# A change to a kernel

A Trainium2 kernel in raw Bass. Each change is traced through the code before it is run; then its result is given, and at the end why.

## The inputs

From the reference program:

~~~python
D_MODEL = 1024
BATCH = 1
SEQ = 512
DEPTH = 1
HEAD_DIM = 64
N_MOBA_HEADS = 6
N_FOX_HEADS = 6
CONV_CH = 256
MOBA_W = N_MOBA_HEADS * HEAD_DIM
FOX_W = N_FOX_HEADS * HEAD_DIM
MIX_W = MOBA_W + FOX_W + CONV_CH
SPLIT_SIZES = [MOBA_W, MOBA_W, MOBA_W, FOX_W, FOX_W, FOX_W, N_FOX_HEADS, CONV_CH, CONV_CH, CONV_CH]
IN_W = int(sum(SPLIT_SIZES))
SPLIT_IDX = [int(v) for v in np.cumsum(SPLIT_SIZES)[:-1]]
MOBA_BLOCK = 256
MOBA_TOPK = 3
MOBA_Q_CHUNK = 32
FOX_Q_BLOCK = 128
CONV_WIDTH = 3
REL_BUCKETS = 32
REL_MAX_DIST = 128
D_FF = -(-8 * D_MODEL // (3 * 256)) * 256
RMS_EPS = 1e-6
kernel_name = "hybrid_moba_fox_shortconv_block"
_drawn_inputs = setup_inputs
def setup_inputs(seed: int = 0) -> dict:
    key = jax.random.key(seed)
    ks = jax.random.split(key, 14)
    f32 = jnp.float32
    nrm = lambda k, shape, s: (jax.random.normal(k, shape, f32) * s).astype(f32)
    return {
        "x": nrm(ks[0], (BATCH, SEQ, D_MODEL), 1.0),
        "w_in": nrm(ks[1], (DEPTH, D_MODEL, IN_W), D_MODEL ** -0.5),
        "b_f": 2.0 + nrm(ks[2], (DEPTH, N_FOX_HEADS), 0.1),
        "conv_w": nrm(ks[3], (DEPTH, CONV_WIDTH, CONV_CH), CONV_WIDTH ** -0.5),
        "w_out": nrm(ks[4], (DEPTH, MIX_W, D_MODEL), MIX_W ** -0.5),
        "rel_bias": nrm(ks[5], (REL_BUCKETS, N_MOBA_HEADS), 0.5),
        "g_pre_mix": 1.0 + nrm(ks[6], (DEPTH, D_MODEL), 0.05),
        "g_post_mix": 1.0 + nrm(ks[7], (DEPTH, D_MODEL), 0.05),
        "g_pre_ffn": 1.0 + nrm(ks[8], (DEPTH, D_MODEL), 0.05),
        "g_post_ffn": 1.0 + nrm(ks[9], (DEPTH, D_MODEL), 0.05),
        "w_gate": nrm(ks[10], (DEPTH, D_MODEL, D_FF), D_MODEL ** -0.5),
        "w_up": nrm(ks[11], (DEPTH, D_MODEL, D_FF), D_MODEL ** -0.5),
        "w_down": nrm(ks[12], (DEPTH, D_FF, D_MODEL), D_FF ** -0.5),
    }
def setup_inputs(seed=0):
    import zlib
    import numpy as np
    out = dict(_drawn_inputs(seed))
    spreads = {}
    factors = {'b_f': 18.787}
    for name, (base, spread) in spreads.items():
        noise = np.random.default_rng([zlib.crc32(name.encode()), seed]).standard_normal(out[name].shape)
        drawn = base * np.exp(spread * noise) if base else spread * noise
        out[name] = __import__('jax').numpy.asarray(drawn.astype(out[name].dtype))
    for name, factor in factors.items():
        out[name] = (out[name] * factor).astype(out[name].dtype)
    return out
~~~

## The kernel

This version passes the check below. Parts that the changes do not touch are left out, as marked.

~~~python
from contextlib import ExitStack
import concourse.bass as bass
from concourse import mybir
ALU = mybir.AluOpType
ACT = mybir.ActivationFunctionType
F32 = mybir.dt.float32
F32R = mybir.dt.float32r
BF16 = mybir.dt.bfloat16
P = 128
SEQ = 512
D = 1024
TT = SEQ // P
KT = D // P
DH = 64
N_MOBA = 6
N_FOX = 6
PAIRS = (N_MOBA + N_FOX) // 2
MOBA_PAIRS = N_MOBA // 2
CONV_CH = 256
D_FF = 2816
FT = D_FF // P
MOBA_W = N_MOBA * DH
FOX_W = N_FOX * DH
EPS = 1e-6
SCALE = DH ** -0.5
MASKED = -1.0e30
BUCKETS = 32
REL = 640
U_WOUT = 24
U_GU = U_WOUT + KT
U_DOWN = U_GU + 2 * FT
WOUT_ORDER = [6, 0, 1, 2, 3, 4, 7, 5]
RAW = 4
LOOP_DOWN = 16
LAST = FT - LOOP_DOWN
PROJ = (0, 1)
SBANK = (2, 3)
TBANK = (4, 5)
OBANK = 6
VTBANK = 7
MIX_BANKS = (2, 0, 2, 0)
GU_BANKS = ((6, 7), (2, 3))
DOWN_BANKS = (0, 4, 6, 2)
STEPS = 8 * PAIRS
def group(p, j):
    return j if p == 0 else 4 + 3 * (p - 1) + j
F_GROUP = 3
CONV_GROUP = group(PAIRS, 0)
GROUPS = CONV_GROUP + 6
def unit_group(u):
    return group(u // 3, u % 3)
def has_hi(G):
    return G != F_GROUP and G < CONV_GROUP and (G if G < 3 else G - 4) % 3 != 2
def finished(g):
    if g < 0:
        return []
    p, s = divmod(g, 8)
    if p < PAIRS - 1:
        return [group(p + 1, j) for j in range(3) if (8 * j + 7) // 3 == s]
    if p == PAIRS - 1:
        return [CONV_GROUP + m for m in range(6) if (8 * m + 7) // 6 == s]
    return []
def splits_at(g):
    if g < 0:
        return []
    p, s = divmod(g, 8)
    if p < PAIRS - 1:
        ahead = {0: 3 * p + 5, 4: 3 * p + 6, 5: 3 * p + 7}
    else:
        ahead = dict(zip((0, 1, 2, 3, 4, 6, 7, 8), range(3 * PAIRS + 2, U_WOUT + 4)))
        s = g - 8 * (PAIRS - 1)
    return [ahead[s]] if s in ahead else []
def hybrid_block(nc, x, w_in_units, w_f, b_f, conv_w, w_out, rel_bias, bucket_onehot, g_pre_mix, g_post_mix,
                 g_pre_ffn, g_post_ffn, w_gate_units, w_up_units, w_down, out):
    rel_rows = nc.dram_tensor("rel_rows", (N_MOBA, REL), F32, kind="Internal")
    cum_rows = nc.dram_tensor("cum_rows", (N_FOX, SEQ), F32, kind="Internal")
    with ExitStack() as ctx:
        def sem(name):
            return ctx.enter_context(nc.semaphore(name))
        base = (nc.sbuf_base + 63) // 64 * 64
        KB = 1024
        def at(name, offset, shape, dt=F32):
            return nc.alloc_sbuf_tensor_at(name, shape, dt, offset=base + offset)
        o = 0
        x_sb = at("x_sb", o, [P, TT, D]); o += 16 * KB
# ... lines 86 to 88 left out
        lact_hi = at("lact_hi", o + 8 * KB, [P, LAST, SEQ], F32R)
        lact_lo = at("lact_lo", o + 20 * KB, [P, LAST, SEQ], F32R); o += 32 * KB
# ... lines 91 to 93 left out
        last_hi = [at(f"last_hi{n}", last_at[n], [P, KT, P], F32R) for n in range(4)]
        last_lo = [at(f"last_lo{n}", last_at[n] + 4 * KB, [P, KT, P], F32R) for n in range(4)]
# ... lines 96 to 99 left out
        w_hi = [at(f"w_hi{n}", o + 8 * KB * n, [P, KT, P], F32R) for n in range(4)]
        w_lo = [at(f"w_lo{n}", o + 8 * KB * n + 4 * KB, [P, KT, P], F32R) for n in range(4)]; o += 32 * KB
# ... lines 102 to 112 left out
        q_hl, q_lh, k_hl = [None] * 2, [None] * 2, [None] * 2
# ... lines 114 to 123 left out
        bias = at("bias", a + 62 * KB, [P, 2, 2, SEQ])
        ext_hi = [at(f"ext_hi{n}", a + 8 * KB * n, [P, KT, P], F32R) for n in range(4)]
        ext_lo = [at(f"ext_lo{n}", a + 8 * KB * n + 4 * KB, [P, KT, P], F32R) for n in range(4)]
# ... lines 127 to 137 left out
        g_post_ffn_b = at("g_post_ffn_b", a + 64 * KB, [P, D])
        ff_y = at("ff_y", a, [P, TT, D])
        ff_sq = at("ff_sq", a + 16 * KB, [P, D])
# ... lines 141 to 147 left out
        wf_hi = at("wf_hi", o, [P, KT, N_FOX], F32R); o += 192
        wf_lo = at("wf_lo", o, [P, KT, N_FOX], F32R); o += 192
        eps = at("eps", o, [P, 1]); o += 32
        bf_c = at("bf_c", o, [N_FOX, 1]); o += 32
        relb = at("relb", o, [BUCKETS + 1, N_MOBA]); o += 32
        sumsq = at("sumsq", o, [P, 4, TT]); o += 64
        std = at("std", o, [P, 4, TT]); o += 64
        rstd = at("rstd", o, [P, 4, TT]); o += 64
        neg_max = at("neg_max", o, [P, STEPS]); o += 192
        row_sum = at("row_sum", o, [P, STEPS]); o += 192
        row_inv = at("row_inv", o, [P, STEPS]); o += 192
        assert base + o <= nc.sbuf_usable_end, (base + o, nc.sbuf_usable_end)
        onehot = at("onehot", a + 62 * KB, [BUCKETS + 1, REL])
        rel_row = at("rel_row", a + 65 * KB, [N_MOBA, REL])
# ... lines 162 to 166 left out
        bank = ctx.enter_context(nc.psum_tensor("bank", [P, 8, SEQ], F32))
# ... lines 168 to 173 left out
        rel_out = sem("rel_out")
# ... lines 175 to 177 left out
        out_done = sem("out_done")
        consts_done = sem("consts_done")
        after_set = sem("after_set")
        rel_done = sem("rel_done")
        rel_copied = sem("rel_copied")
        sq_done = sem("sq_done")
        std_done = sem("std_done")
# ... lines 185 to 190 left out
        lo_done = sem("lo_done")
        wf_hi_done = sem("wf_hi_done")
        wf_lo_done = sem("wf_lo_done")
        proj_done = sem("proj_done")
        proj_hi = sem("proj_hi")
        proj_read = sem("proj_read")
        swapped = sem("swapped")
        vT_done = sem("vT_done")
        v_hi_done = sem("v_hi_done")
        v_lo_done = sem("v_lo_done")
        f_z_done = sem("f_z_done")
        f_log_done = sem("f_log_done")
        f_cum_done = sem("f_cum_done")
# ... lines 204 to 211 left out
        pv_done = sem("pv_done")
# ... lines 213 to 216 left out
        conv_lo = sem("conv_lo")
        mix_unit_used = sem("mix_unit_used")
# ... lines 219 to 227 left out
        silu_done = sem("silu_done")
        act_done = sem("act_done")
        act_hi_done = sem("act_hi_done")
        act_lo_done = sem("act_lo_done")
        down_done = sem("down_done")
        down_tile = sem("down_tile")
        ff_normed = sem("ff_normed")
        y_done = sem("y_done")
        SQ1, SQ2, SQ3, SQ4 = range(4)
        def norm_no(n, t):
            return {SQ1: t + 1, SQ2: TT + 2 * t + 1, SQ3: TT + 2 * t + 2, SQ4: 3 * TT + t + 1}[n]
        def split_slot(u):
            if U_WOUT + 4 <= u < U_GU:
                return ext_hi[u - U_WOUT - 4], ext_lo[u - U_WOUT - 4]
            if U_GU <= u < U_GU + 2:
                return fst_hi[u - U_GU], fst_lo[u - U_GU]
            if u >= U_DOWN + LOOP_DOWN:
                return last_hi[u - U_DOWN - LOOP_DOWN], last_lo[u - U_DOWN - LOOP_DOWN]
            return w_hi[u % 4], w_lo[u % 4]
        block = ctx.enter_context(nc.Block())
        @block.sync
        def _(sp):
            def load(u, src, free_value=None):
                if free_value is not None:
                    sp.wait_ge(lo_done, free_value)
                sp.dma_start(raw[u % RAW][:, :, :], src).then_inc(raw_in[u % RAW], 16)
            def unit(w, n):
                return w[n].rearrange("p (k n) -> p k n", n=P)
            def rows(w, k):
                return w[P * k:P * (k + 1), :].rearrange("p (k n) -> p k n", n=P)
            for t in range(TT):
                sp.dma_start(x_sb[:, t, :], x[P * t:P * (t + 1), :]).then_inc(x_in[t], 16)
            load(0, unit(w_in_units, 0))
            sp.dma_start(g_mix_c[:, :], g_pre_mix).then_inc(small_in, 16)
            sp.dma_start(bf_c[:, :], b_f).then_inc(small_in, 16)
            sp.dma_start(conv_w_c[:, :, :], conv_w).then_inc(small_in, 16)
            load(1, unit(w_in_units, 1))
            load(2, unit(w_in_units, 2))
            sp.dma_start(relb[0:BUCKETS, :], rel_bias).then_inc(tables_in, 16)
            sp.dma_start(onehot[:, :], bucket_onehot).then_inc(tables_in, 16)
            sp.dma_start(wf_raw[:, :, :], w_f).then_inc(wf_in, 16)
            for u in range(3, U_WOUT):
                load(u, unit(w_in_units, u), u - RAW + 1 if u >= RAW else None)
            for n, k in enumerate(WOUT_ORDER):
                load(U_WOUT + n, rows(w_out, k), U_WOUT + n - RAW + 1)
            with sp.Fori(0, FT // 2) as i:
                for j in range(4):
                    w = (w_gate_units, w_up_units)[j % 2]
                    load(U_GU + j, w[bass.ds(i * 2 + j // 2, 1)].rearrange("o p (k n) -> (o p) k n", n=P),
                         i * 4 + (U_GU + j - RAW + 1))
            with sp.Fori(0, LOOP_DOWN // 4) as i:
                for j in range(4):
                    load(U_DOWN + j, w_down[bass.ds(i * (4 * P) + P * j, P), :].rearrange("p (k n) -> p k n", n=P),
                         i * 4 + (U_DOWN + j - RAW + 1))
            for f in range(LOOP_DOWN, FT):
                load(U_DOWN + f, rows(w_down, f), U_DOWN + f - RAW + 1)
            for t in range(TT):
                sp.wait_ge(y_done, t + 1)
                sp.dma_start(out[P * t:P * (t + 1), :], ff_y[:, t, :]).then_inc(out_done, 16)
            sp.wait_ge(out_done, 16 * TT)
        @block.gpsimd
        def _(pool):
            nc.gpsimd.memset(eps[:, :], EPS).then_inc(consts_done, 1)
            nc.gpsimd.memset(ident[:, :], 1.0).then_inc(consts_done, 1)
            nc.gpsimd.memset(ident_b[:, :], 1.0).then_inc(consts_done, 1)
            nc.gpsimd.memset(mask_b[:, :], 0.0).then_inc(consts_done, 1)
            pool.wait_ge(consts_done, 4)
            for m in (ident, ident_b):
                nc.gpsimd.affine_select(out=m[:, :], in_=m[:, :], compare_op=ALU.is_equal, fill=0.0, base=0,
                                        pattern=[[-1, P]], channel_multiplier=1).then_inc(consts_done, 1)
            nc.gpsimd.affine_select(out=mask_b[:, :], in_=mask_b[:, :], compare_op=ALU.is_ge, fill=MASKED, base=0,
                                    pattern=[[-1, P]], channel_multiplier=1).then_inc(consts_done, 1)
            nc.gpsimd.memset(f_one[:, :], 1.0).then_inc(consts_done, 1)
            pool.wait_ge(sq_done, TT)
            for m in (v_hi[0], v_lo[0], v_hi[1], v_lo[1]):
                nc.gpsimd.memset(m[:, :, 1, :].bitcast(F32), 0.0).then_inc(consts_done, 1)
            pool.wait_ge(rel_copied, 2)
            pool.dma_start(rel_rows.ap(), rel_row[:, :]).then_inc(rel_out, 16)
            for p in range(PAIRS):
                s = p % 2
                if p == 0:
                    pool.wait_ge(rel_out, 16)
                if p == MOBA_PAIRS:
                    pool.wait_ge(cum_out, 16)
                if p >= 2:
                    pool.wait_ge(biased, 8 * (p - 1))
                for h in range(2):
                    if p < MOBA_PAIRS:
                        src = bass.AP(rel_rows, (2 * p + h) * REL, [[1, P], [1, SEQ]])
                    else:
                        src = bass.AP(cum_rows, (2 * (p - MOBA_PAIRS) + h) * SEQ, [[0, P], [1, SEQ]])
                    pool.dma_start(bias[:, s, h, :], src).then_inc(bias_in[s], 16)
                pool.wait_ge(proj_read, group(p, 0) + 1)
                if p == 0:
                    pool.wait_ge(consts_done, 12)
                for n in range(4):
                    h, to = divmod(n, 2)
                    if 4 * p + n:
                        pool.wait_ge(swapped, 4 * p + n)
                    nc.gpsimd.tensor_copy(q_lh[s][DH * to:DH * (to + 1), h, :],
                                          q_hl[s][DH - DH * to:P - DH * to, h, :]).then_inc(swapped, 1)
                if p == 0:
                    pool.wait_ge(f_cum_done, 1)
                    pool.dma_start(cum_rows.ap(), f_cum[:, :]).then_inc(cum_out, 16)
            pool.wait_ge(pv_done, 2 * PAIRS)
            pool.wait_ge(biased, STEPS)
            pool.dma_start(g_post_mix_b[:, :], g_post_mix.partition_broadcast(P)).then_inc(g_mix_in, 16)
            pool.dma_start(g_pre_ffn_b[:, :], g_pre_ffn.partition_broadcast(P)).then_inc(g_mix_in, 16)
            pool.wait_ge(sq_done, 3 * TT)
            pool.dma_start(g_post_ffn_b[:, :], g_post_ffn.partition_broadcast(P)).then_inc(g_ffn_in, 16)
        @block.scalar
        def _(act_e):
            def split(u, value=None):
                hi, _ = split_slot(u)
                v = u if value is None else value
                act_e.wait_ge(raw_in[u % RAW], 16 * (v // RAW + 1) if value is None else value)
                nc.scalar.copy(hi[:, :, :], raw[u % RAW][:, :, :]).then_inc(hi_done, 1)
            def sum_squares(n, t, src, junk):
                nc.scalar.activation(junk, src, ACT.Square, accum_out=sumsq[:, n, t:t + 1]).then_inc(sq_done, 1)
                act_e.wait_ge(sq_done, norm_no(n, t))
                nc.scalar.activation(std[:, n, t:t + 1], sumsq[:, n, t:t + 1], ACT.Sqrt, bias=eps[:, :],
                                     scale=1.0 / D).then_inc(std_done, 1)
# ... lines 350 to 379 left out
            def evac_v(p):
                act_e.wait_ge(vT_done, p + 1)
                if p >= 2:
                    act_e.wait_ge(pv_done, 2 * (p - 1))
                nc.scalar.copy(v_hi[p % 2][:, :, 0:3:2, :],
                               bank[:, VTBANK, :].rearrange("p (j h d) -> p j h d", j=TT, h=2)).then_inc(v_hi_done, 1)
            def evac_pT(g):
                i = g % 4
                act_e.wait_ge(t_done, g + 1)
                if g >= 4:
                    act_e.wait_ge(pv_done, g // 4)
                nc.scalar.copy(pT_hi[:, 0:i + 1, P * i:P * (i + 1)],
                               bank[:, TBANK[g % 2], 0:P * (i + 1)].rearrange("p (j q) -> p j q", q=P)
                               ).then_inc(pT_hi_done, 1)
            def evac_o(p):
                act_e.wait_ge(pv_done, 2 * p + 2)
                nc.scalar.copy(cat_hi[:, p, :], bank[:, OBANK, :]).then_inc(o_hi, 1)
            def forget_log():
                act_e.wait_ge(f_z_done, 2)
                nc.scalar.activation(f_abs[:, :], f_abs[:, :], ACT.Exp, scale=-1.0).then_inc(f_log_done, 1)
                act_e.wait_ge(f_log_done, 1)
                nc.scalar.activation(f_log[:, :], f_abs[:, :], ACT.Ln, bias=1.0).then_inc(f_log_done, 1)
# ... lines 402 to 406 left out
            for g in range(STEPS + 2):
# ... lines 408 to 411 left out
                        act_e.wait_ge(t_done, g - 1)
                    n = P * (g % 4 + 1)
                    nc.scalar.activation(probs[:, g % 2, 0:n], logits[:, g % 2, 0:n], ACT.Exp, scale=-1.0,
                                         bias=neg_max[:, g:g + 1], accum_out=row_sum[:, g:g + 1]
                                         ).then_inc(exp_done, 1)
                for u in splits_at(g):
                    if 4 <= u:
                        act_e.wait_ge(proj_done, unit_group(u - 4) + 1)
                    split(u)
                if g >= 1:
                    for G in finished(g - 1):
                        evac_hi(G)
                if p < PAIRS and s == 2:
                    evac_v(p)
# ... lines 426 to 429 left out
                if g >= 9 and (g - 9) % 8 == 1:
                    evac_o((g - 9) // 8)
                if g - 8 * (PAIRS - 1) in conv_hi_at:
                    c = conv_hi_at[g - 8 * (PAIRS - 1)]
                    act_e.wait_ge(proj_read, CONV_GROUP + 3 * c + 3)
                    nc.scalar.copy(cat_hi[:, 6 + c, :], conv_o[:, :]).then_inc(conv_hi, 1)
            act_e.wait_ge(pv_done, 2 * PAIRS - 2)
            split(U_WOUT + 4)
            act_e.wait_ge(t_done, STEPS)
            split(U_WOUT + 5)
            evac_o(PAIRS - 1)
            split(U_WOUT + 6)
            split(U_WOUT + 7)
            split(U_GU)
            split(U_GU + 1)
            def evac_h2(t):
                for b in range(2):
                    act_e.wait_ge(h2T_done, 2 * t + b + 1)
                    nc.scalar.copy(hn_hi[:, 4 * b:4 * b + 4, P * t:P * (t + 1)],
                                   bank[:, TBANK[b], :].rearrange("p (k q) -> p k q", q=P)).then_inc(h2_hi, 1)
            for t in range(TT):
                if t == TT - 1:
                    for n in range(2):
                        act_e.wait_ge(mix_unit_used, 3 + n)
                        split(U_GU + 2 + n)
                if t >= 1:
                    evac_h2(t - 1)
                act_e.wait_ge(mix_done, t + 1)
                b = MIX_BANKS[t]
                sum_squares(SQ2, t, bank[:, b:b + 2, :].rearrange("p a n -> p (a n)"), mix_sq[:, :])
# ... lines 460 to 462 left out
            def silu(f, par):
                act_e.wait_ge(gate_done, f + 1)
                if isinstance(f, int) and f == 0:
                    act_e.wait_ge(up_done, 1)
                if not isinstance(f, int) or f >= 2:
                    act_e.wait_ge(act_done, f - 1)
                nc.scalar.activation(silu_g[:, par, :], bank[:, GU_BANKS[par][0], :], ACT.Silu).then_inc(silu_done, 1)
            def split_gu(f, par):
                act_e.wait_ge(up_done, f + 1)
                for n in range(2):
                    u = U_GU + 4 + 2 * par + n
                    split(u, f * 8 + (16 * (u // RAW + 1) - 8 * par))
            def act_split(f, n):
                dst = act_hi[:, n, :] if n < 2 else lact_hi[:, n - 2, :]
                nc.scalar.copy(dst, act[:, f, :]).then_inc(act_hi_done, 1)
# ... lines 478 to 488 left out
            def down_turn(i, j):
                act_e.wait_ge(down_done, i * 4 + (j + 1))
                split(U_DOWN + 4 + j, i * 16 + 16 * ((U_DOWN + 4) // RAW + 1))
                if isinstance(i, int):
                    act_split(4 * i + j + 2, j % 2)
                else:
                    nc.scalar.copy(act_hi[:, j % 2, :], act[:, bass.ds(i * 4 + (j + 2), 1), :].rearrange(
                        "p o n -> p (o n)")).then_inc(act_hi_done, 1)
# ... lines 497 to 502 left out
                act_split(f + 2, n)
                split(U_DOWN + LOOP_DOWN + n)
            for n in range(LAST):
                act_split(LOOP_DOWN + n, 2 + n)
                if n + 2 < LAST:
                    split(U_DOWN + LOOP_DOWN + n + 2)
            for t in range(TT):
                act_e.wait_ge(down_tile, t + 1)
                b = DOWN_BANKS[t]
                sum_squares(SQ4, t, bank[:, b:b + 2, :].rearrange("p a n -> p (a n)"), ff_sq[:, :])
        @block.vector
        def _(dve):
            def split(u, value=None):
                hi, lo = split_slot(u)
                dve.wait_ge(hi_done, u + 1 if value is None else value)
                nc.vector.tensor_tensor(lo[:, :, :], raw[u % RAW][:, :, :], hi[:, :, :],
                                        ALU.subtract).then_inc(lo_done, 1)
            def inverse_std(n, t):
                dve.wait_ge(std_done, norm_no(n, t))
                nc.vector.reciprocal(rstd[:, n, t:t + 1], std[:, n, t:t + 1]).then_inc(rstd_done, 1)
                dve.wait_ge(rstd_done, norm_no(n, t))
            nc.vector.memset(relb[BUCKETS:BUCKETS + 1, :], MASKED).then_inc(after_set, 1)
# ... lines 525 to 588 left out
            def forget_z():
                dve.wait_ge(proj_done, F_GROUP + 1)
                nc.vector.tensor_scalar(f_z[:, :], bank[0:N_FOX, PROJ[F_GROUP % 2], :], bf_c[:, :], None, ALU.add
                                        ).then_inc(proj_read, 1)
                dve.wait_ge(proj_read, F_GROUP + 1)
                nc.vector.tensor_scalar(f_abs[:, :], f_z[:, :], -1.0, None, ALU.mult).then_inc(f_z_done, 1)
                dve.wait_ge(f_z_done, 1)
                nc.vector.tensor_tensor(f_abs[:, :], f_z[:, :], f_abs[:, :], ALU.max).then_inc(f_z_done, 1)
            def forget_cum():
                dve.wait_ge(f_log_done, 2)
                nc.vector.scalar_tensor_tensor(out=f_z[:, :], in0=f_z[:, :], scalar=0.0, in1=f_log[:, :],
                                               op0=ALU.min, op1=ALU.subtract).then_inc(f_z_done, 1)
                dve.wait_ge(f_z_done, 3)
                dve.wait_ge(consts_done, 8)
                nc.vector.tensor_tensor_scan(f_cum[:, :], f_one[:, :], f_z[:, :], 0.0, ALU.mult,
                                             ALU.subtract).then_inc(f_cum_done, 1)
            def evac_v(p):
                dve.wait_ge(v_hi_done, p + 1)
                nc.vector.tensor_tensor(v_lo[p % 2][:, :, 0:3:2, :],
                                        bank[:, VTBANK, :].rearrange("p (j h d) -> p j h d", j=TT, h=2),
                                        v_hi[p % 2][:, :, 0:3:2, :], ALU.subtract).then_inc(v_lo_done, 1)
            def evac_pT(g):
                i = g % 4
                dve.wait_ge(pT_hi_done, g + 1)
                nc.vector.tensor_tensor(pT_lo[:, 0:i + 1, P * i:P * (i + 1)],
                                        bank[:, TBANK[g % 2], 0:P * (i + 1)].rearrange("p (j q) -> p j q", q=P),
                                        pT_hi[:, 0:i + 1, P * i:P * (i + 1)], ALU.subtract).then_inc(pT_lo_done, 1)
            def evac_o(p):
                dve.wait_ge(o_hi, p + 1)
                nc.vector.tensor_tensor(cat_lo[:, p, :], bank[:, OBANK, :], cat_hi[:, p, :], ALU.subtract
                                        ).then_inc(o_lo, 1)
# ... lines 620 to 628 left out
            for g in range(STEPS + 2):
# ... lines 630 to 666 left out
                    evac_o((g - 9) // 8)
                if g - 8 * (PAIRS - 1) in conv_lo_at:
                    c = conv_lo_at[g - 8 * (PAIRS - 1)]
                    dve.wait_ge(conv_hi, c + 1)
                    nc.vector.tensor_tensor(cat_lo[:, 6 + c, :], conv_o[:, :], cat_hi[:, 6 + c, :], ALU.subtract
                                            ).then_inc(conv_lo, 1)
            split(U_WOUT + 4)
            split(U_WOUT + 5)
            evac_o(PAIRS - 1)
            for u in range(U_WOUT + 6, U_GU + 2):
                split(u)
            def evac_h2(t):
                for b in range(2):
                    dve.wait_ge(h2_hi, 2 * t + b + 1)
                    nc.vector.tensor_tensor(hn_lo[:, 4 * b:4 * b + 4, P * t:P * (t + 1)],
                                            bank[:, TBANK[b], :].rearrange("p (k q) -> p k q", q=P),
                                            hn_hi[:, 4 * b:4 * b + 4, P * t:P * (t + 1)], ALU.subtract
                                            ).then_inc(h2_lo, 1)
# ... lines 685 to 707 left out
            def gated(f, par):
                dve.wait_ge(silu_done, f + 1)
                dve.wait_ge(up_done, f + 1)
                dst = act[:, f, :] if isinstance(f, int) else \
                    act[:, bass.ds(f, 1), :].rearrange("p o n -> p (o n)")
                nc.vector.tensor_tensor(dst, bank[:, GU_BANKS[par][1], :], silu_g[:, par, :], ALU.mult
                                        ).then_inc(act_done, 1)
                for n in range(2):
                    split(U_GU + 4 + 2 * par + n, f * 2 + (U_GU + 4 + n + 1))
            def act_split(f, n, count):
                hi = act_hi[:, n, :] if n < 2 else lact_hi[:, n - 2, :]
                lo = act_lo[:, n, :] if n < 2 else lact_lo[:, n - 2, :]
                src = act[:, f, :] if isinstance(f, int) else act[:, bass.ds(f, 1), :].rearrange("p o n -> p (o n)")
                dve.wait_ge(act_hi_done, count)
                nc.vector.tensor_tensor(lo, src, hi, ALU.subtract).then_inc(act_lo_done, 1)
# ... lines 723 to 738 left out
            for n in range(LAST):
                act_split(LOOP_DOWN + n, 2 + n, LOOP_DOWN + n + 1)
                if n + 2 < LAST:
                    split(U_DOWN + LOOP_DOWN + n + 2)
            dve.wait_ge(g_ffn_in, 16)
            dve.wait_ge(act_lo_done, FT)
            for t in range(TT):
                inverse_std(SQ4, t)
                b = DOWN_BANKS[t]
                nc.vector.scalar_tensor_tensor(out=ff_y[:, t, :], in0=bank[:, b:b + 2, :].rearrange("p a n -> p (a n)"),
                                               scalar=rstd[:, SQ4, t:t + 1], in1=g_post_ffn_b[:, :], op0=ALU.mult,
                                               op1=ALU.mult).then_inc(ff_normed, 1)
                dve.wait_ge(ff_normed, t + 1)
                nc.vector.tensor_tensor(ff_y[:, t, :], ff_y[:, t, :], x_sb[:, t, :], ALU.add).then_inc(y_done, 1)
        @block.tensor
        def _(pe):
            def product(out_ap, st, mv, first, last, check=False):
                (sh, sl), (mh, ml) = st, mv
                nc.tensor.matmul(out_ap, sh, mh, start=first, stop=False, skip_group_check=check)
                nc.tensor.matmul(out_ap, sh, ml, start=False, stop=False, skip_group_check=check)
                return nc.tensor.matmul(out_ap, sl, mh, start=False, stop=last, skip_group_check=check)
            pe.wait_ge(consts_done, 5)
            for t in range(TT):
                pe.wait_ge(xn_done, t + 1)
# ... lines 763 to 773 left out
            def proj_step(G, u, k):
                if k == 0:
                    pe.wait_ge(lo_done, u + 1)
                    if G >= 2:
                        pe.wait_ge(proj_read, G - 1)
                hi, lo = w_hi[u % 4], w_lo[u % 4]
                mm = product(bank[:, PROJ[G % 2], :], (hi[:, k, :], lo[:, k, :]), (hn_hi[:, k, :], hn_lo[:, k, :]),
                             k == 0, k == KT - 1)
                if k == KT - 1:
                    mm.then_inc(proj_done, 1)
            def relative_rows():
                pe.wait_ge(tables_in, 32)
                pe.wait_ge(after_set, 1)
                nc.tensor.matmul(bank[0:N_MOBA, OBANK, :], relb[:, :], onehot[:, 0:SEQ], start=True, stop=True)
                nc.tensor.matmul(bank[0:N_MOBA, VTBANK, 0:REL - SEQ], relb[:, :], onehot[:, SEQ:REL], start=True,
                                 stop=True).then_inc(rel_done, 1)
# ... lines 790 to 799 left out
            for k in range(KT):
                mm = product(bank[0:P, PROJ[F_GROUP % 2], :][0:N_FOX], (wf_hi[:, k, :], wf_lo[:, k, :]),
                             (hn_hi[:, k, :], hn_lo[:, k, :]), k == 0, k == KT - 1)
            mm.then_inc(proj_done, 1)
            def logits_step(g):
                p, s = divmod(g, 8)
                h, i = divmod(s, 4)
                n = P * (i + 1)
                if s == 0:
                    pe.wait_ge(proj_read, group(p, 1) + 1)
                    pe.wait_ge(swapped, 4 * p + 4)
                if g >= 2:
                    pe.wait_ge(biased, g - 1)
                b = SBANK[g % 2]
                q = slice(P * i, P * (i + 1))
                k_ap = k_hl[p % 2][:, h, 0:n]
                nc.tensor.matmul(bank[:, b, 0:n], q_hl[p % 2][:, h, q], k_ap, start=True, stop=False,
# ... lines 817 to 824 left out
            def transpose_step(g):
                i = g % 4
                pe.wait_ge(normed, g + 1)
                if g >= 2:
                    pe.wait_ge(pT_lo_done, g - 1)
                for j in range(i + 1):
                    mm = nc.tensor.transpose(bank[:, TBANK[g % 2], P * j:P * (j + 1)],
                                             probs[:, g % 2, P * j:P * (j + 1)], ident[:, :])
                mm.then_inc(t_done, 1)
            def pv(head):
                p, h = divmod(head, 2)
                pe.wait_ge(pT_lo_done, 4 * head + 4)
                pe.wait_ge(v_lo_done, p + 1)
                if h == 0 and p >= 1:
                    pe.wait_ge(o_lo, p)
                for j in range(TT):
                    vh = v_hi[p % 2][:, j, h:h + 2, :].rearrange("p a d -> p (a d)")
                    vl = v_lo[p % 2][:, j, h:h + 2, :].rearrange("p a d -> p (a d)")
                    mm = product(bank[:, OBANK, P * j:SEQ], (vh, vl),
                                 (pT_hi[:, j, P * j:SEQ], pT_lo[:, j, P * j:SEQ]),
                                 h == 0 and j == 0, h == 1 and j == TT - 1, check=True)
                mm.then_inc(pv_done, 1)
            def v_tokens(p):
                pe.wait_ge(proj_read, group(p, 2) + 1)
                if p >= 1:
                    pe.wait_ge(v_lo_done, p)
                for j in range(TT):
                    mm = nc.tensor.transpose(bank[:, VTBANK, P * j:P * (j + 1)], vT[:, P * j:P * (j + 1)],
                                             ident[:, :])
                mm.then_inc(vT_done, 1)
            def mix_part(t, n):
                k = WOUT_ORDER[n]
                if t == 0:
                    pe.wait_ge(lo_done, U_WOUT + n + 1)
                    if k < PAIRS:
                        pe.wait_ge(o_lo, k + 1)
                    else:
                        pe.wait_ge(conv_lo, k - PAIRS + 1)
                hi, lo = split_slot(U_WOUT + n)
                for h in range(2):
                    c = slice(4 * h, 4 * h + 4)
                    mm = product(bank[:, MIX_BANKS[t] + h, :],
                                 (cat_hi[:, k, P * t:P * (t + 1)], cat_lo[:, k, P * t:P * (t + 1)]),
                                 (hi[:, c, :].rearrange("p k n -> p (k n)"), lo[:, c, :].rearrange("p k n -> p (k n)")),
                                 n == 0, n == KT - 1)
                if t == TT - 1 and n < 7:
                    mm.then_inc(mix_unit_used, 1)
                if n == KT - 1:
                    mm.then_inc(mix_done, 1)
# ... lines 874 to 897 left out
            def h2_tokens(t):
                pe.wait_ge(h2_done, t + 1)
                for b in range(2):
                    if t >= 1:
                        pe.wait_ge(h2_lo, 2 * t - 1 + b)
                    else:
                        pe.wait_ge(pT_lo_done, STEPS)
                    for k in range(4 * b, 4 * b + 4):
                        mm = nc.tensor.transpose(bank[:, TBANK[b], P * (k % 4):P * (k % 4 + 1)],
                                                 mix_y[:, t % 2, P * k:P * (k + 1)], ident[:, :])
                    mm.then_inc(h2T_done, 1)
            for t in range(1, TT):
                if t == 1:
                    pe.wait_ge(proj_read, GROUPS)
                else:
                    pe.wait_ge(mix_normed, t - 1)
                for n in range(KT):
                    mix_part(t, n)
                    if n == 5:
                        h2_tokens(t - 1)
            def ff_half(slot, b, tokens):
                for k in range(KT):
                    mm = product(bank[:, b, tokens], (slot[0][:, k, :], slot[1][:, k, :]),
                                 (hn_hi[:, k, tokens], hn_lo[:, k, tokens]), k == 0, k == KT - 1)
                return mm
            pe.wait_ge(lo_done, U_GU + 2)
            pe.wait_ge(h2_lo, 2 * (TT - 1))
            pe.wait_ge(o_lo, PAIRS)
            pe.wait_ge(v_lo_done, PAIRS)
            early, late, every = slice(0, SEQ - P), slice(SEQ - P, SEQ), slice(0, SEQ)
# ... lines 928 to 938 left out
            ff_half(g1, GU_BANKS[1][0], late).then_inc(gate_done, 1)
            pe.wait_ge(lo_done, U_GU + 4)
            ff_half(u1, GU_BANKS[1][1], every).then_inc(up_done, 1)
            with pe.Fori(1, FT // 2) as i:
                for par in range(2):
                    pe.wait_ge(lo_done, i * 4 + (U_GU + 2 * par + 2))
                    pe.wait_ge(act_done, i * 2 + (par - 1))
                    for n, done in enumerate((gate_done, up_done)):
                        s = 2 * par + n
                        ff_half((w_hi[s], w_lo[s]), GU_BANKS[par][n], every).then_inc(done, 1)
            def down(units, acts, t, first, last):
                for h in range(2):
                    c = slice(4 * h, 4 * h + 4)
                    mm = product(bank[:, DOWN_BANKS[t] + h, :],
                                 (acts[0][:, P * t:P * (t + 1)], acts[1][:, P * t:P * (t + 1)]),
                                 (units[0][:, c, :].rearrange("p k n -> p (k n)"),
                                  units[1][:, c, :].rearrange("p k n -> p (k n)")), first, last)
                return mm
            pe.wait_ge(mix_normed, TT)
            def down_turn(j, count, first):
                pe.wait_ge(act_lo_done, count)
                for t in range(TT):
                    if first and t >= 2:
                        pe.wait_ge(act_done, FT - TT + 1 + t)
                    mm = down((w_hi[j], w_lo[j]), (act_hi[:, j % 2, :], act_lo[:, j % 2, :]), t, first, False)
                mm.then_inc(down_done, 1)
            for j in range(4):
                pe.wait_ge(lo_done, U_DOWN + j + 1)
                down_turn(j, j + 1, j == 0)
            with pe.Fori(1, LOOP_DOWN // 4) as i:
                for j in range(4):
                    pe.wait_ge(lo_done, i * 4 + (U_DOWN + j + 1))
                    down_turn(j, i * 4 + (j + 1), False)
            for t in range(TT):
                for n in range(LAST):
                    if t == 0:
                        pe.wait_ge(lo_done, U_DOWN + LOOP_DOWN + n + 1)
                        pe.wait_ge(act_lo_done, LOOP_DOWN + n + 1)
                    mm = down((last_hi[n], last_lo[n]), (lact_hi[:, n, :], lact_lo[:, n, :]), t, False,
                              n == LAST - 1)
                mm.then_inc(down_tile, 1)
def bucket_table():
    import math
    import numpy as np
    dist = np.maximum(np.arange(REL) - (P - 1), 0)
    exact = BUCKETS // 2
    far = np.log(np.maximum(dist, 1).astype(np.float32) / np.float32(exact)) / np.float32(math.log(128 / exact))
    large = np.minimum(exact + (far * np.float32(BUCKETS - exact)).astype(np.int32), BUCKETS - 1)
    bucket = np.where(dist < exact, dist, large)
    bucket = np.where(np.arange(REL) < P - 1, BUCKETS, bucket)
    return (np.arange(BUCKETS + 1)[:, None] == bucket[None, :]).astype(np.float32)
def kernel(x, w_in, b_f, conv_w, w_out, rel_bias, g_pre_mix, g_post_mix, g_pre_ffn, g_post_ffn, w_gate, w_up,
# ... lines 991 to 994 left out
    def units(w):
        w = np.asarray(w)
        n = w.shape[1] // P
        return np.ascontiguousarray(w.reshape(KT, P, n, P).transpose(2, 1, 0, 3).reshape(n, P, KT * P))
# ... lines 999 to 1024 left out
    for name, a in arrays.items():
        a = np.ascontiguousarray(a)
        ins[f"in_{name}"] = a
        args.append(nc.dram_tensor(f"in_{name}", a.shape, mybir.dt.from_np(a.dtype), kind="ExternalInput").ap())
    out = nc.dram_tensor("out", (SEQ, D), F32, kind="ExternalOutput").ap()
# ... lines 1030 to 1033 left out
~~~

## The check

Each version is built for the chip and then run in the instruction-level simulator with its race detector on. The run must end, and the outputs must be finite and agree with the reference within bounds. A version can fail by a data race, a semaphore race, a deadlock, NaN or inf, wrong values, a read of memory that it has not written, or a refusal by the build. The simulator fills memory that was never written with NaN and refuses most reads of bytes that still belong to an earlier tile.

## Change 1, to the kernel above

~~~diff
--- before.py
+++ after.py
@@ -47,8 +47,14 @@
 F_GROUP = 3
 CONV_GROUP = group(PAIRS, 0)
 GROUPS = CONV_GROUP + 6
+WOUT_SLOT = (0, 1, "ext0", 2, 3, "ext1", "ext2", "ext3")
 def unit_group(u):
     return group(u // 3, u % 3)
+def slot_groups(u):
+    if u < U_WOUT:
+        return unit_group(u - 4) + 1
+    slot = WOUT_SLOT[u - U_WOUT]
+    return unit_group(U_WOUT - 4 + slot) + 1 if isinstance(slot, int) else 0
 def has_hi(G):
     return G != F_GROUP and G < CONV_GROUP and (G if G < 3 else G - 4) % 3 != 2
 def finished(g):
@@ -65,11 +71,9 @@
         return []
     p, s = divmod(g, 8)
     if p < PAIRS - 1:
-        ahead = {0: 3 * p + 5, 4: 3 * p + 6, 5: 3 * p + 7}
-    else:
-        ahead = dict(zip((0, 1, 2, 3, 4, 6, 7, 8), range(3 * PAIRS + 2, U_WOUT + 4)))
-        s = g - 8 * (PAIRS - 1)
-    return [ahead[s]] if s in ahead else []
+        return [u for at, u in ((0, 3 * p + 5), (4, 3 * p + 6), (5, 3 * p + 7)) if at == s]
+    s = g - 8 * (PAIRS - 1)
+    return [3 * PAIRS + 2 + n for n, at in enumerate((0, 1, 2, 3, 4, 6, 6, 7, 8)) if at == s]
 def hybrid_block(nc, x, w_in_units, w_f, b_f, conv_w, w_out, rel_bias, bucket_onehot, g_pre_mix, g_post_mix,
                  g_pre_ffn, g_post_ffn, w_gate_units, w_up_units, w_down, out):
     rel_rows = nc.dram_tensor("rel_rows", (N_MOBA, REL), F32, kind="Internal")
@@ -151,6 +155,8 @@
         bf_c = at("bf_c", o, [N_FOX, 1]); o += 32
         relb = at("relb", o, [BUCKETS + 1, N_MOBA]); o += 32
         sumsq = at("sumsq", o, [P, 4, TT]); o += 64
+        half_sum = at("half_sum", o, [P, 2]); o += 32
+        half_eps = at("half_eps", o, [P, 1]); o += 32
         std = at("std", o, [P, 4, TT]); o += 64
         rstd = at("rstd", o, [P, 4, TT]); o += 64
         neg_max = at("neg_max", o, [P, STEPS]); o += 192
@@ -194,7 +200,7 @@
         proj_done = sem("proj_done")
         proj_hi = sem("proj_hi")
         proj_read = sem("proj_read")
-        swapped = sem("swapped")
+        swapped = [sem(f"swapped{n}") for n in range(2)]
         vT_done = sem("vT_done")
         v_hi_done = sem("v_hi_done")
         v_lo_done = sem("v_lo_done")
@@ -231,14 +237,19 @@
         act_lo_done = sem("act_lo_done")
         down_done = sem("down_done")
         down_tile = sem("down_tile")
+        half_eps_done = sem("half_eps_done")
+        half_scaled = sem("half_scaled")
         ff_normed = sem("ff_normed")
         y_done = sem("y_done")
         SQ1, SQ2, SQ3, SQ4 = range(4)
         def norm_no(n, t):
             return {SQ1: t + 1, SQ2: TT + 2 * t + 1, SQ3: TT + 2 * t + 2, SQ4: 3 * TT + t + 1}[n]
         def split_slot(u):
-            if U_WOUT + 4 <= u < U_GU:
-                return ext_hi[u - U_WOUT - 4], ext_lo[u - U_WOUT - 4]
+            if U_WOUT <= u < U_GU:
+                slot = WOUT_SLOT[u - U_WOUT]
+                if isinstance(slot, int):
+                    return w_hi[slot], w_lo[slot]
+                return ext_hi[int(slot[3])], ext_lo[int(slot[3])]
             if U_GU <= u < U_GU + 2:
                 return fst_hi[u - U_GU], fst_lo[u - U_GU]
             if u >= U_DOWN + LOOP_DOWN:
@@ -281,10 +292,14 @@
                          i * 4 + (U_DOWN + j - RAW + 1))
             for f in range(LOOP_DOWN, FT):
                 load(U_DOWN + f, rows(w_down, f), U_DOWN + f - RAW + 1)
-            for t in range(TT):
+            for t in range(TT - 1):
                 sp.wait_ge(y_done, t + 1)
                 sp.dma_start(out[P * t:P * (t + 1), :], ff_y[:, t, :]).then_inc(out_done, 16)
-            sp.wait_ge(out_done, 16 * TT)
+            for h in range(2):
+                sp.wait_ge(y_done, TT + h)
+                sp.dma_start(out[P * (TT - 1):SEQ, SEQ * h:SEQ * (h + 1)], ff_y[:, TT - 1, SEQ * h:SEQ * (h + 1)]
+                             ).then_inc(out_done, 16)
+            sp.wait_ge(out_done, 16 * (TT + 1))
         @block.gpsimd
         def _(pool):
             nc.gpsimd.memset(eps[:, :], EPS).then_inc(consts_done, 1)
@@ -301,9 +316,13 @@
             pool.wait_ge(sq_done, TT)
             for m in (v_hi[0], v_lo[0], v_hi[1], v_lo[1]):
                 nc.gpsimd.memset(m[:, :, 1, :].bitcast(F32), 0.0).then_inc(consts_done, 1)
-            pool.wait_ge(rel_copied, 2)
-            pool.dma_start(rel_rows.ap(), rel_row[:, :]).then_inc(rel_out, 16)
-            for p in range(PAIRS):
+            def swap(p):
+                s = p % 2
+                pool.wait_ge(proj_hi, 2 * p + 1)
+                pool.dma_start(q_lh[s][DH:P, :, :], q_hl[s][0:DH, :, :]).then_inc(swapped[s], 16)
+                pool.wait_ge(proj_read, group(p, 0) + 1)
+                pool.dma_start(q_lh[s][0:DH, :, :], q_hl[s][DH:P, :, :]).then_inc(swapped[s], 16)
+            def load_bias(p):
                 s = p % 2
                 if p == 0:
                     pool.wait_ge(rel_out, 16)
@@ -317,16 +336,14 @@
                     else:
                         src = bass.AP(cum_rows, (2 * (p - MOBA_PAIRS) + h) * SEQ, [[0, P], [1, SEQ]])
                     pool.dma_start(bias[:, s, h, :], src).then_inc(bias_in[s], 16)
-                pool.wait_ge(proj_read, group(p, 0) + 1)
-                if p == 0:
-                    pool.wait_ge(consts_done, 12)
-                for n in range(4):
-                    h, to = divmod(n, 2)
-                    if 4 * p + n:
-                        pool.wait_ge(swapped, 4 * p + n)
-                    nc.gpsimd.tensor_copy(q_lh[s][DH * to:DH * (to + 1), h, :],
-                                          q_hl[s][DH - DH * to:P - DH * to, h, :]).then_inc(swapped, 1)
-                if p == 0:
+            swap(0)
+            pool.wait_ge(rel_copied, 2)
+            pool.dma_start(rel_rows.ap(), rel_row[:, :]).then_inc(rel_out, 16)
+            for p in range(PAIRS):
+                load_bias(p)
+                if p >= 1:
+                    swap(p)
+                if p == 1:
                     pool.wait_ge(f_cum_done, 1)
                     pool.dma_start(cum_rows.ap(), f_cum[:, :]).then_inc(cum_out, 16)
             pool.wait_ge(pv_done, 2 * PAIRS)
@@ -415,8 +432,11 @@
                                          bias=neg_max[:, g:g + 1], accum_out=row_sum[:, g:g + 1]
                                          ).then_inc(exp_done, 1)
                 for u in splits_at(g):
-                    if 4 <= u:
-                        act_e.wait_ge(proj_done, unit_group(u - 4) + 1)
+                    if slot_groups(u):
+                        act_e.wait_ge(proj_done, slot_groups(u))
+                    else:
+                        act_e.wait_ge(pv_done, 2 * PAIRS - 2)
+                        act_e.wait_ge(vT_done, PAIRS)
                     split(u)
                 if g >= 1:
                     for G in finished(g - 1):
@@ -433,8 +453,6 @@
                     c = conv_hi_at[g - 8 * (PAIRS - 1)]
                     act_e.wait_ge(proj_read, CONV_GROUP + 3 * c + 3)
                     nc.scalar.copy(cat_hi[:, 6 + c, :], conv_o[:, :]).then_inc(conv_hi, 1)
-            act_e.wait_ge(pv_done, 2 * PAIRS - 2)
-            split(U_WOUT + 4)
             act_e.wait_ge(t_done, STEPS)
             split(U_WOUT + 5)
             evac_o(PAIRS - 1)
@@ -450,7 +468,7 @@
             for t in range(TT):
                 if t == TT - 1:
                     for n in range(2):
-                        act_e.wait_ge(mix_unit_used, 3 + n)
+                        act_e.wait_ge(mix_unit_used, 4 + n)
                         split(U_GU + 2 + n)
                 if t >= 1:
                     evac_h2(t - 1)
@@ -506,10 +524,22 @@
                 act_split(LOOP_DOWN + n, 2 + n)
                 if n + 2 < LAST:
                     split(U_DOWN + LOOP_DOWN + n + 2)
-            for t in range(TT):
+            for t in range(TT - 1):
                 act_e.wait_ge(down_tile, t + 1)
                 b = DOWN_BANKS[t]
                 sum_squares(SQ4, t, bank[:, b:b + 2, :].rearrange("p a n -> p (a n)"), ff_sq[:, :])
+            t, b = TT - 1, DOWN_BANKS[TT - 1]
+            for h in range(2):
+                act_e.wait_ge(down_tile, TT + h)
+                nc.scalar.activation(ff_sq[:, 0:SEQ], bank[:, b + h, :], ACT.Square,
+                                     accum_out=half_sum[:, h:h + 1]).then_inc(sq_done, 1)
+                act_e.wait_ge(sq_done, norm_no(SQ4, t) + h)
+                if h == 0:
+                    nc.scalar.activation(half_eps[:, :], half_sum[:, 0:1], ACT.Identity, bias=eps[:, :],
+                                         scale=1.0 / D).then_inc(half_eps_done, 1)
+                    act_e.wait_ge(half_eps_done, 1)
+            nc.scalar.activation(std[:, SQ4, t:t + 1], half_sum[:, 1:2], ACT.Sqrt, bias=half_eps[:, :],
+                                 scale=1.0 / D).then_inc(std_done, 1)
         @block.vector
         def _(dve):
             def split(u, value=None):
@@ -670,11 +700,13 @@
                     dve.wait_ge(conv_hi, c + 1)
                     nc.vector.tensor_tensor(cat_lo[:, 6 + c, :], conv_o[:, :], cat_hi[:, 6 + c, :], ALU.subtract
                                             ).then_inc(conv_lo, 1)
-            split(U_WOUT + 4)
             split(U_WOUT + 5)
             evac_o(PAIRS - 1)
-            for u in range(U_WOUT + 6, U_GU + 2):
-                split(u)
+            split(U_WOUT + 6)
+            split(U_WOUT + 7)
+            dve.wait_ge(conv_lo, 2)
+            split(U_GU)
+            split(U_GU + 1)
             def evac_h2(t):
                 for b in range(2):
                     dve.wait_ge(h2_hi, 2 * t + b + 1)
@@ -742,7 +774,7 @@
                     split(U_DOWN + LOOP_DOWN + n + 2)
             dve.wait_ge(g_ffn_in, 16)
             dve.wait_ge(act_lo_done, FT)
-            for t in range(TT):
+            for t in range(TT - 1):
                 inverse_std(SQ4, t)
                 b = DOWN_BANKS[t]
                 nc.vector.scalar_tensor_tensor(out=ff_y[:, t, :], in0=bank[:, b:b + 2, :].rearrange("p a n -> p (a n)"),
@@ -750,6 +782,17 @@
                                                op1=ALU.mult).then_inc(ff_normed, 1)
                 dve.wait_ge(ff_normed, t + 1)
                 nc.vector.tensor_tensor(ff_y[:, t, :], ff_y[:, t, :], x_sb[:, t, :], ALU.add).then_inc(y_done, 1)
+            t, b = TT - 1, DOWN_BANKS[TT - 1]
+            halves = (slice(0, SEQ), slice(SEQ, D))
+            for h, c in enumerate(halves):
+                dve.wait_ge(sq_done, norm_no(SQ4, t) + h)
+                nc.vector.tensor_tensor(ff_y[:, t, c], bank[:, b + h, :], g_post_ffn_b[:, c], ALU.mult
+                                        ).then_inc(half_scaled, 1)
+            inverse_std(SQ4, t)
+            dve.wait_ge(half_scaled, 2)
+            for c in halves:
+                nc.vector.scalar_tensor_tensor(out=ff_y[:, t, c], in0=ff_y[:, t, c], scalar=rstd[:, SQ4, t:t + 1],
+                                               in1=x_sb[:, t, c], op0=ALU.mult, op1=ALU.add).then_inc(y_done, 1)
         @block.tensor
         def _(pe):
             def product(out_ap, st, mv, first, last, check=False):
@@ -807,7 +850,7 @@
                 n = P * (i + 1)
                 if s == 0:
                     pe.wait_ge(proj_read, group(p, 1) + 1)
-                    pe.wait_ge(swapped, 4 * p + 4)
+                    pe.wait_ge(swapped[p % 2], 32 * (p // 2 + 1))
                 if g >= 2:
                     pe.wait_ge(biased, g - 1)
                 b = SBANK[g % 2]
@@ -835,6 +878,8 @@
                 p, h = divmod(head, 2)
                 pe.wait_ge(pT_lo_done, 4 * head + 4)
                 pe.wait_ge(v_lo_done, p + 1)
+                if head == 0:
+                    pe.wait_ge(consts_done, 12)
                 if h == 0 and p >= 1:
                     pe.wait_ge(o_lo, p)
                 for j in range(TT):
@@ -913,7 +958,7 @@
                     pe.wait_ge(mix_normed, t - 1)
                 for n in range(KT):
                     mix_part(t, n)
-                    if n == 5:
+                    if n == (5 if t == TT - 1 else 6):
                         h2_tokens(t - 1)
             def ff_half(slot, b, tokens):
                 for k in range(KT):
@@ -946,8 +991,8 @@
                     for n, done in enumerate((gate_done, up_done)):
                         s = 2 * par + n
                         ff_half((w_hi[s], w_lo[s]), GU_BANKS[par][n], every).then_inc(done, 1)
-            def down(units, acts, t, first, last):
-                for h in range(2):
+            def down(units, acts, t, first, last, halves=range(2)):
+                for h in halves:
                     c = slice(4 * h, 4 * h + 4)
                     mm = product(bank[:, DOWN_BANKS[t] + h, :],
                                  (acts[0][:, P * t:P * (t + 1)], acts[1][:, P * t:P * (t + 1)]),
@@ -970,13 +1015,14 @@
                     pe.wait_ge(lo_done, i * 4 + (U_DOWN + j + 1))
                     down_turn(j, i * 4 + (j + 1), False)
             for t in range(TT):
-                for n in range(LAST):
-                    if t == 0:
-                        pe.wait_ge(lo_done, U_DOWN + LOOP_DOWN + n + 1)
-                        pe.wait_ge(act_lo_done, LOOP_DOWN + n + 1)
-                    mm = down((last_hi[n], last_lo[n]), (lact_hi[:, n, :], lact_lo[:, n, :]), t, False,
-                              n == LAST - 1)
-                mm.then_inc(down_tile, 1)
+                for halves in ((range(2),) if t < TT - 1 else ((0,), (1,))):
+                    for n in range(LAST):
+                        if t == 0:
+                            pe.wait_ge(lo_done, U_DOWN + LOOP_DOWN + n + 1)
+                            pe.wait_ge(act_lo_done, LOOP_DOWN + n + 1)
+                        mm = down((last_hi[n], last_lo[n]), (lact_hi[:, n, :], lact_lo[:, n, :]), t, False,
+                                  n == LAST - 1, halves)
+                    mm.then_inc(down_tile, 1)
 def bucket_table():
     import math
     import numpy as np
~~~

### Trace

1. Hunks in order.
- `WOUT_SLOT`, `slot_groups`: slots for units 24..31 and the group each split waits for.
- `splits_at`: last pair now covers units 20..28.
- `half_sum`, `half_eps`: two small SBUF tiles.
- `swapped`: a list of two; `half_eps_done`, `half_scaled` are new.
- `split_slot`: follows `WOUT_SLOT`.
- sync: last output tile goes out in two halves.
- Pool: four `tensor_copy` become two DMAs in `swap(p)`; `load_bias` is split off; `swap(0)` moves before `rel_copied`; the `f_cum` store moves to p == 1.
- ACT: new wait choice in the loop, unit 28 moves into the loop, `mix_unit_used` 4 + n, tail in halves.
- DVE: `split(28)` leaves the tail, a `conv_lo` wait is added, tail in halves.
- PE: `swapped` wait, `consts_done` 12 in `pv(0)`, `h2_tokens` after n = 6 except at t = 3, `down` by halves.

2. Do the w_out slots match what last used them? `unit_group(20)` = group(6,2) = 21 and `unit_group(23)` = group(7,2) = 24. Unit 24 takes slot 0 and waits proj_done 22, the group of unit 20. Unit 25 takes slot 1, last used by unit 21: 23. Unit 26 takes ext0. Unit 27 takes slot 2, unit 22: 24. Unit 28 takes slot 3, unit 23: 25. All match `proj_step`, which reads `w_hi[u % 4]`. The dropped `4 <= u` guard is harmless, because the smallest unit that `splits_at` returns is 5.

3. Does the new schedule keep the unit order and avoid a cycle? Positions (0,1,2,3,4,6,6,7,8) give 20,21,22,23,24,25,26,27,28, one each and ascending, so `hi_done` and `lo_done` stay numbered by unit. At position 7 unit 27 waits 24, as unit 26 did before; at 8 unit 28 waits 25, as unit 27 did. g = 48 lies inside `range(STEPS + 2)`. Unit 26 at g = 46 waits pv_done 10, heads 0..9, whose last steps are 36..39, and vT_done 6, which ACT's own `evac_v(5)` already met at g = 42. No cycle there. Unit 29 follows 28 on both engines.

4. Is ext0 free at g = 46? It lies at a to a + 8 KB. The old split waited for pv_done 10 after the loop. The placement of what shares those bytes is left out. The two waits cover the parity-0 v tiles (pair 4 was their last user) and vT, which would fill 3 + 3 + 2 KB. The printed lines show no conflict; the layout is not guessed further.

5. Gate and up units 34, 35 go to slots 34 % 4 = 2 and 3, which hold w_out n = 3 and n = 4. `mix_unit_used` rises once per n below 7 at t = 3, so n = 3 finishes at 4 and n = 4 at 5. `wait_ge(mix_unit_used, 4 + n)` gives 4 and 5. Correct. Units 36, 37 use slots 0 and 1, and wait on `up_done`, after all mixing.

6. Could moving `h2_tokens` hang? At t = 3 ACT waits for 5 before `evac_h2(2)`. PE reaches 5 after n = 4, and its `h2_tokens(2)` after n = 5 waits for h2_lo 3 and 4, from `evac_h2(1)`, which DVE issued at t = 2. At t = 1 the transposes after n = 6 come before n = 7 and `mix_done`; ACT runs `evac_h2(0)` before waiting on mix_done 2. That clears.

7. `swap(p)`, the hi half: `proj_hi` counts groups with `has_hi`, two per pair, so q of pair p is number 2p + 1. Is one increment per group right? evac_hi is left out, so that is not settled by a printed line; the lo half waits proj_read group(p,0) + 1, that is 1, 5, 8, the count the copies used. The Trainium skill (DMA: Bandwidth & Descriptors) lets a GpSimd-issued DMA cast, so float32r operands are legal, and both tiles are in SBUF with the partitions in dim 0.

8. Do the semaphores of the swap hold? Each swap adds 32 to its parity: p = 0 gives 32, p = 2 gives 64, p = 4 gives 96; PE waits 32 * (p // 2 + 1). Only the full sum of both DMAs satisfies it, which is what that page asks. Swap p + 2 is issued behind `load_bias(p + 2)`, whose biased wait 8(p + 1) follows pair p's logits, so q_lh is free and no increment overlaps an unfinished wait. For p = 3: biased 16, pairs 0 and 1. Good.

9. Waits removed with the copies: Pool's consts_done 12 once reached PE through `swapped`. Counts: 4 + 3 + 1 + 4 = 12. `pv` of head 0 now waits 12 before it reads the zero columns; `evac_v` writes `0:3:2` only, other bytes. Nothing is lost.

10. Pool order: `swap(0)` needs only group 0; no printed line makes that group depend on `rel_copied` or a bias load. `rel_row` is stored before `load_bias(0)` overwrites it, through rel_out 16. `cum_rows` is stored at p = 1, and `load_bias(3)` waits cum_out 16. `load_bias(2)` comes after f_cum_done, which needs nothing that Pool issues after that wait. No loop.

11. The DVE `conv_lo` 2 wait is met by increments issued before it in the loop. Could ACT's write of `fst_hi[0]` now run early? Unit 32's load needs lo_done 29, now an in-loop split, while ACT first passes `evac_o(5)` and so pv_done 12. Where conv scratch lies, and `conv_lo_at`, are left out, so this remains an unseen point.

12. The last tile on PE: banks 2 and 3. Half 0 runs n = 0..5 on bank 2, down_tile 4; half 1 on bank 3, down_tile 5. `stop` falls at n = 5 of each. ACT reads bank 2 after 4, sq_done 16; DVE reads bank 2 after 16, and PE is then on bank 3. DVE reads bank 3 after 17. No two engines meet in a bank.

13. Does DVE's earlier write of `ff_y[:, 3, 0:512]` hit operands PE still reads? Those bytes are in a + 12 to a + 16 KB. `last_hi`/`last_lo` pairs span 8 KB and lact tiles 12 KB; one touching that window would also touch `ff_y` tile 2 (written after down_tile 3) or `ff_sq` (written after down_tile 1), both already written while PE read them. So no overlap.

14. Tail arithmetic: half_eps = s0/D + eps, std = sqrt(s1/D + half_eps), right. ACT waits sq_done 16, half_eps_done 1, sq_done 17 before each use, so the same-engine reads are covered; the junk rewrite waits 16 too. std_done reaches 16, as `inverse_std` expects. `half_scaled` 2 precedes the in-place read. (bank·g)·rstd + x matches. y_done gives 4 and 5; out_done 80 = 16·5.

15. Space grows by 64 bytes; the total cannot be formed from the printed lines.

16. No fault follows from the printed lines. The riskiest new accesses are the hi-half DMA, closed by `pool.wait_ge(proj_hi, 2 * p + 1)`, and the early ext0 write, closed by `act_e.wait_ge(vT_done, PAIRS)` with pv_done 10. Both lean on parts left out, so a race is the main remaining risk; the forecast is that it passes.

Verdict before the run: it passes the check (chance of passing: 80 in 100).

### Result

The version passed the check.

## Why change 1 passed

A near version failed with a data race:

~~~text
RaceCondition: Single-core race (core 0)
READ(v_hi0_78) without proper synchronization with prior op WRITE(v_hi0_78) which is Pool instruction #14, but this READ is only synchronized with Pool instructions through #10.
Prior Instruction I-347 :  PL Memset wait:S[sq_done]>=4 out=[dt.float32@v_hi0_78_set+64:[[768, 128], [192, 4], [1, 64]]] mode=Const constant=0  update:S[consts_done]++1
Current Instruction I-2301 :  PE Matmult wait:S[v_lo_done]>=1 out=[dt.float32@bank_set+3072:[[4096, 128], [1, 512]]] in=[dt.float32r@pT_hi_83_set:[[2048, 128], [1, 512]], dt.float32r@v_hi0_78_set:[[768, 128], [1, 128]]] start_tensor_calc=True stop_tensor_calc=False tile_size=(128, 128) tile_position=(0, 0) 
~~~

From that version to this one:

~~~diff
--- before.py
+++ after.py
@@ -703,6 +703,9 @@
             split(U_WOUT + 5)
             evac_o(PAIRS - 1)
-            for u in range(U_WOUT + 6, U_GU + 2):
-                split(u)
+            split(U_WOUT + 6)
+            split(U_WOUT + 7)
+            dve.wait_ge(conv_lo, 2)
+            split(U_GU)
+            split(U_GU + 1)
             def evac_h2(t):
                 for b in range(2):
@@ -876,4 +879,6 @@
                 pe.wait_ge(pT_lo_done, 4 * head + 4)
                 pe.wait_ge(v_lo_done, p + 1)
+                if head == 0:
+                    pe.wait_ge(consts_done, 12)
                 if h == 0 and p >= 1:
                     pe.wait_ge(o_lo, p)
~~~

The weakest place is the zero padding of the v tiles. Pool writes `m[:, :, 1, :]` after `sq_done`, while `evac_v` on ACT and DVE writes only `0:3:2`. `pv` reads `h:h + 2`, so it always takes the padding column too. PE's `v_lo_done` wait covers the ACT and DVE writes, not Pool's.

Before the change, Pool waited `consts_done` 12 ahead of its `tensor_copy` instructions, and PE waited `swapped` 4 before the first logits. That chain protected the padding as a side effect. Change 1 replaces the copies with DMAs and drops the Pool wait. `if head == 0: pe.wait_ge(consts_done, 12)` restores the order: 4 memsets, 3 selects, `f_one` and 4 padding memsets make 12.

The near version lacks that line. Its message pairs memset I-347, writing `v_hi0_78` at +64, with matmul I-2301, reading 128 contiguous columns under `v_lo_done` 1 only. PE was ordered through Pool instruction #10, and the memset is #14.

The rule is that engines are ordered only through semaphores. The Trainium skill's architecture page states it and the message applies it. The added `conv_lo` wait concerns other buffers, and this message says nothing about it.

On a chip. No chip run of this version is shown, and a pass in the simulator leaves that open.

The trace in hindsight. The forecast was right. Step 9 decided it: it counted 4 + 3 + 1 + 4 = 12, saw that the removed wait had reached PE through `swapped`, and named the replacement in `pv`. That is the pair the near version raced on. Step 16 ranked two other accesses as riskier and did not mention this one.

The recounted waits hold: 22 to 25 for the w_out slots, 4 and 5 for `mix_unit_used`, 16 and 17 for `sq_done`, 80 for `out_done`.

Steps 4, 7 and 11 rested on left-out lines: the ext0 neighbours, the `proj_hi` count in `evac_hi`, and the conv scratch. Step 13 inferred a placement from older writes. The pass settles these doubts for the simulator only.

To carry over. When a copy between engines is replaced or its waits are removed, list every buffer whose order travelled through that copy's semaphore, including padding set once at the start, and find the wait that now covers its first reader.
